# A change to a kernel

A Trainium2 kernel in Tile. Each change is traced through the code before it is run; then its result is given, and at the end why.

## The inputs

From the reference program:

~~~python
D_MODEL = 2048
BATCH = 1
SEQ = 256
DEPTH = 1
HEAD_DIM = 64
N_NSA_HEADS = D_MODEL // (2 * HEAD_DIM)
N_NSA_KV = N_NSA_HEADS // 4
NSA_HPG = N_NSA_HEADS // N_NSA_KV
N_SB_HEADS = D_MODEL // (4 * HEAD_DIM)
N_FOX_HEADS = D_MODEL // (4 * HEAD_DIM)
MIX_WIDTH = (N_NSA_HEADS + N_SB_HEADS + N_FOX_HEADS) * HEAD_DIM
CMP_LEN = 32
CMP_STRIDE = 16
SLC_LEN = 64
SLC_TOPK = 8
WINDOW = 512
Q_BLOCK = 128
N_GROUPS = 4
EXPERTS_PER_GROUP = 4
N_EXPERTS = N_GROUPS * EXPERTS_PER_GROUP
INNER_TOPK = 2
D_FF_EXPERT = D_MODEL // 8
ALPHA = (2 * DEPTH) ** 0.25
BETA_INIT = (8 * DEPTH) ** -0.25
EPS = 1e-5
NEG_BIG = -1e30
SEL_BONUS = 1e6
NSA_Q_W = N_NSA_HEADS * HEAD_DIM
NSA_KV_W = N_NSA_KV * HEAD_DIM
SB_W = N_SB_HEADS * HEAD_DIM
FOX_W = N_FOX_HEADS * HEAD_DIM
PROJ_SIZES = (NSA_Q_W, NSA_KV_W, NSA_KV_W, NSA_KV_W, NSA_KV_W, NSA_KV_W, NSA_KV_W, 3 * N_NSA_HEADS, SB_W, SB_W, SB_W, FOX_W, FOX_W, FOX_W, N_FOX_HEADS)
V_PARTS = (2, 4, 6, 10, 13)
F32 = jnp.float32
~~~

The reference program's inputs, by name, type and shape:

~~~text
x: float32 [1, 256, 2048]
w_in: float32 [1, 2048, 5688]
cmp_pos_k: float32 [1, 32, 64]
cmp_w1_k: float32 [1, 32, 64, 64]
cmp_w2_k: float32 [1, 64, 64]
cmp_pos_v: float32 [1, 32, 64]
cmp_w1_v: float32 [1, 32, 64, 64]
cmp_w2_v: float32 [1, 64, 64]
fox_forget_bias: float32 [1, 8]
norm_nsa: float32 [1, 1024]
norm_sb: float32 [1, 512]
norm_fox: float32 [1, 512]
w_out: float32 [1, 2048, 2048]
ln1_g: float32 [1, 2048]
ln1_b: float32 [1, 2048]
router_group_w: float32 [1, 2048, 4]
router_group_b: float32 [1, 4]
router_expert_w: float32 [1, 2048, 16]
router_expert_b: float32 [1, 16]
expert_w_gate: float32 [1, 16, 2048, 256]
expert_w_up: float32 [1, 16, 2048, 256]
expert_w_down: float32 [1, 16, 256, 2048]
ln2_g: float32 [1, 2048]
ln2_b: float32 [1, 2048]
~~~

## The kernel

This version passes the check below. Parts that the changes do not touch are left out, as marked.

~~~python
from contextlib import ExitStack
import numpy as np
import concourse.bacc as bacc
import concourse.bass as bass
import concourse.tile as tile
from concourse import mybir
from concourse._compat import with_exitstack
from concourse.bass_utils import run_bass_kernel_spmd
from concourse.masks import make_identity
F32 = mybir.dt.float32
F32R = mybir.dt.float32r
I32 = mybir.dt.int32
U32 = mybir.dt.uint32
# ... lines 14 to 16 left out
PSUM = bass.MemoryType.PSUM
DRAM = bass.MemoryType.DRAM
P = 128
T = 256
D = 2048
KT = D // P
HD = 64
NCMP = 15
NG = 4
EPG = 4
DFF = 256
ALPHA = 2.0 ** 0.25
EPS = 1e-5
# ... lines 30 to 32 left out
@with_exitstack
def kernel_body(
    ctx: ExitStack, tc: tile.TileContext,
    x, xT, wt, wn, ws, pos, w1, w2, foxb, gains, wo,
    ln1c, ln1r, rw, rb, egu, edn, ln2r, out,
):
    nc = tc.nc
    V, A, G, PE = nc.vector, nc.scalar, nc.gpsimd, nc.tensor
# ... lines 41 to 69 stand in the diff
    ones = cst.tile([P, P], F32, name="ones")
    V.memset(ones, 1.0)
    epsc = cst.tile([P, 1], F32, name="epsc")
    V.memset(epsc, EPS)
    big = ctx.enter_context(tc.tile_pool(name="big", bufs=1))
    hi_t = big.tile([P, KT * T], F32R, name="hi_t")
    lo_t = big.tile([P, KT * T], F32R, name="lo_t")
    full = big.tile([P, KT * T], F32, name="full")
    by_k = lambda t: t.rearrange("p (k n) -> p k n", k=KT)
    by_t = lambda t: t.rearrange("p (t n) -> p t n", t=2)
    psp = ctx.enter_context(tc.tile_pool(name="psp", bufs=2, space=PSUM))
    def ps_proj():
        return psp.tile([P, 512], F32, name="pj", bufs=2)
    def ps_s():
        return psp.tile([P, 512], F32, name="s", bufs=3)
    def ps_t():
        return psp.tile([P, 512], F32, name="t", bufs=2)
    def ps_o():
        return psp.tile([P, 512], F32, name="o", bufs=1)
# ... lines 89 to 123 stand in the diff
        pw0 = pctx.enter_context(tc.tile_pool(name="pw0", bufs=1))
        dist = pa.tile([P, 384], F32, name="dist")
        idist = pw0.tile([P, 384], I32, name="idist")
        G.iota(idist[:, 0:128], pattern=[[-1, 128]], base=0, channel_multiplier=1)
        G.iota(idist[:, 128:384], pattern=[[-1, 256]], base=128, channel_multiplier=1)
        G.tensor_copy(dist, idist)
        G.affine_select(out=dist[:, 0:128], in_=dist[:, 0:128], pattern=[[-1, 128]], base=0,
                        channel_multiplier=1, compare_op=ALU.is_ge, fill=FAR)
        G.affine_select(out=dist[:, 128:384], in_=dist[:, 128:384], pattern=[[-1, 256]], base=128,
                        channel_multiplier=1, compare_op=ALU.is_ge, fill=FAR)
        idc = pw0.tile([P, 2, 16], I32, name="idc")
        G.iota(idc, pattern=[[128, 2], [-16, 16]], base=-31, channel_multiplier=1)
        dc = pa.tile([P, 2, 16], F32, name="dc")
        G.tensor_copy(dc, idc)
        G.affine_select(out=dc, in_=dc, pattern=[[128, 2], [-16, 16]], base=-31,
                        channel_multiplier=1, compare_op=ALU.is_ge, fill=FAR)
        G.memset(dc[:, :, 15:16], FAR)
        bc = pa.tile([P, 2, 16, 16], F32, name="bc")
        for gp in range(2):
            for h in range(4):
                for half in range(2):
                    s = gp * 8 + h * 2 + half
                    head = (gp * 2 + half) * 4 + h
                    V.tensor_scalar(bc[:, :, s, :], dc, -SLOPE[head], NEG, op0=ALU.mult, op1=ALU.max)
        rowok = pa.tile([P, 2], F32, name="rowok")
        V.memset(rowok, 1.0)
        G.affine_select(out=rowok, in_=rowok, pattern=[[128, 2]], base=-31, channel_multiplier=1,
                        compare_op=ALU.is_ge, fill=0.0)
        lnc = pw0.tile([P, 2, KT], F32, name="lnc")
        nc.scalar.dma_start(lnc, ln1c)
        rwt = pw0.tile([P, KT, 32], F32, name="rwt")
        nc.scalar.dma_start(rwt, rw)
        rbt = pw0.tile([P, 20], F32, name="rbt")
        nc.scalar.dma_start(rbt, rb.to_broadcast([P, 20]))
        gw = cst.tile([P, KT, 32], F32, name="gw")
        bw = pw0.tile([P, KT, 32], F32, name="bw")
        V.tensor_tensor(gw, rwt, lnc[:, 0, :][:, :, None].to_broadcast([P, KT, 32]), op=ALU.mult)
        V.tensor_tensor(bw, rwt, lnc[:, 1, :][:, :, None].to_broadcast([P, KT, 32]), op=ALU.mult)
        crow = pw0.tile([P, 2, 32], F32, name="crow")
        V.tensor_reduce(crow[:, 0, :], gw.rearrange("p k e -> p e k"), axis=AX.X, op=ALU.add)
        V.tensor_reduce(crow[:, 1, :], bw.rearrange("p k e -> p e k"), axis=AX.X, op=ALU.add)
        cps = ps_t()
        PE.matmul(cps[:, 0:64], ones, crow.rearrange("p a b -> p (a b)"), start=True, stop=True)
        cc = cst.tile([P, 2, 20], F32, name="cc")
        V.tensor_copy(cc[:, 0, :], cps[:, 0:20])
        V.tensor_tensor(cc[:, 1, :], cps[:, 32:52], rbt, op=ALU.add)
        sum4 = cst.tile([P, 32], F32, name="sum4")
# ... lines 171 to 175 left out
        G.iota(ranki, pattern=[[-1, 16]], base=16, channel_multiplier=0)
        G.tensor_copy(rank, ranki)
        ut = cst.tile([P, P], F32, name="ut")
        G.affine_select(out=ut, in_=ones, pattern=[[1, P]], base=0, channel_multiplier=-1,
                        compare_op=ALU.is_gt, fill=0.0)
        sif = cst.tile([P, P], F32, name="sif")
        sii = pw0.tile([P, P], I32, name="sii")
        G.iota(sii, pattern=[[1, P]], base=1, channel_multiplier=0)
        G.tensor_copy(sif, sii)
        info = cst.tile([P, 2, 20], F32, name="info")
        tidi = pw0.tile([P, 2], I32, name="tidi")
        G.iota(tidi, pattern=[[128, 2]], base=1, channel_multiplier=1)
# ... lines 188 to 192 left out
        G.affine_select(out=blkm, in_=blkm, pattern=[[-16, 8]], base=0, channel_multiplier=1,
                        compare_op=ALU.is_ge, fill=0.0)
        G.affine_select(out=blkm, in_=blkm, pattern=[[16, 8]], base=15, channel_multiplier=-1,
                        compare_op=ALU.is_ge, fill=0.0)
# ... lines 197 to 201 left out
        with tc.tile_pool(name="pq", bufs=1) as pq:
            for kv in range(2):
# ... lines 204 to 222 left out
                hp = ps_s()
# ... lines 224 to 230 left out
                V.tensor_scalar(hx.rearrange("p (g n) -> p g n", g=4)[:, :, 0:NCMP],
                                hp[0:HD, 0:60].rearrange("p (g n) -> p g n", g=4), hb, None, op0=ALU.add)
                u = pq.tile([HD, 64], F32, name="u")
                c0 = float(np.sqrt(2.0 / np.pi))
                V.tensor_tensor(u, hx, hx, op=ALU.mult)
                V.tensor_scalar(u, u, 0.044715 * -2.0 * c0, -2.0 * c0, op0=ALU.mult, op1=ALU.add)
                V.tensor_tensor(u, u, hx, op=ALU.mult)
                V.tensor_scalar(u, u, 80.0, None, op0=ALU.min)
                A.activation(u, u, AF.Exp)
                V.tensor_scalar(u, u, 1.0, None, op0=ALU.add)
                V.reciprocal(u, u)
                hg = pq.tile([HD, 4, 16], F32, name="hg")
                V.tensor_tensor(hg.rearrange("p g n -> p (g n)"), u, hx, op=ALU.mult)
                if kv == 0:
                    kp = ps_s()
                    PE.matmul(kp[:, 0:64], w2k.rearrange("p a b -> p (a b)"), hg.rearrange("p g n -> p (g n)"),
                              start=True, stop=True)
                    kpv = kp[:, 0:64].rearrange("p (gp hf n) -> p gp hf n", gp=2, hf=2)
                    V.tensor_copy(KC[0:64, :, 0, 0:NCMP], kpv[0:64, :, 0, 0:NCMP])
                    V.tensor_copy(KC[64:128, :, 1, 0:NCMP], kpv[64:128, :, 1, 0:NCMP])
                else:
                    hr = pq.tile([HD, 4, 8, 16], F32, name="hr")
                    V.tensor_copy(hr, hg[:, :, None, :].to_broadcast([HD, 4, 8, 16]))
                    vp = ps_s()
                    for g in range(4):
                        PE.matmul(vp[:, g * HD:(g + 1) * HD], hr[:, g, :, :].rearrange("p a b -> p (a b)"),
                                  w2v, start=True, stop=True)
                    vpv = vp[:, 0:256].rearrange("p (gp hf d) -> p gp hf d", gp=2, hf=2)
                    for gp in range(2):
                        V.tensor_tensor(VZ[:, gp].rearrange("p (h hf) d -> p h hf d", hf=2),
                                        vpv[:, gp][:, None, :, :].to_broadcast([P, 4, 2, HD]),
# ... lines 262 to 275 stand in the diff
        gps = ps_t()
        for t in range(2):
            PE.transpose(gps[:, t * 48:t * 48 + 48], sm[0:48, t * P:t * P + P], ident[0:48, 0:48])
        gtf = gt.rearrange("p a b -> p (a b)")
        V.tensor_scalar(gtf, gps[:, 0:96], -1.0, 80.0, op0=ALU.mult, op1=ALU.min)
        A.activation(gtf, gtf, AF.Exp)
        V.tensor_scalar(gtf, gtf, 1.0, None, op0=ALU.add)
        V.reciprocal(gtf, gtf)
# ... lines 284 to 286 left out
        ff = slice(64, 72)
        lf = pq.tile([P, T], F32, name="lf")
        lx = pq.tile([P, T], F32, name="lx")
        V.tensor_scalar(lx[ff], sm[ff], fb[ff], None, op0=ALU.add)
        A.activation(lf[ff], lx[ff], AF.Abs)
        A.activation(lf[ff], lf[ff], AF.Exp, scale=-1.0)
        A.activation(lf[ff], lf[ff], AF.Ln, bias=1.0)
        V.scalar_tensor_tensor(lf[ff], lx[ff], 0.0, lf[ff], op0=ALU.min, op1=ALU.subtract)
# ... lines 295 to 297 left out
        V.tensor_tensor_scan(cT[ff], onesr[ff], lf[ff], 0.0, ALU.mult, ALU.add)
        cps = ps_t()
        for t in range(2):
            PE.transpose(cps[:, t * 8:t * 8 + 8], cT[ff, t * P:t * P + P], ident[ff, 64:72])
        cq = pa.tile([P, 2, 8], F32, name="cq")
        V.tensor_copy(cq.rearrange("p a b -> p (a b)"), cps[:, 0:16])
        cd = dram.tile([8, T], F32, name="cd")
        nc.scalar.dma_start(cd, cT[ff])
        pctx.close()
        pw = ctxa.enter_context(tc.tile_pool(name="pw", bufs=2))
        qT = pa.tile([P, 8, T], F32, name="qT")
        pcT = pa.tile([P, 2, T], F32, name="pcT")
        def proj_q(c):
            A.activation(qT[:, c, :], proj_T(), AF.Copy, scale=0.125)
        def compressed(gp):
            scv = ps_s()[:, 0:T].rearrange("p (t s n) -> p t s n", t=2, s=8)
# ... lines 314 to 350 left out
        yT, yTh, yTl = by_k(full), by_k(hi_t), by_k(lo_t)
# ... lines 352 to 359 left out
        def finish_group(c0, c1, ssq):
            ps = ps_t()
# ... lines 362 to 371 left out
        def transposes(blocks, k):
            tp = ps_t()
# ... lines 374 to 382 left out
        for c in range(8):
# ... lines 384 to 394 left out
            for half in range(2):
                head = (gp * 2 + half) * 4 + h
                bias = pw.tile([P, 384], F32, name="bias")
# ... lines 398 to 400 left out
                for t in range(2):
                    ks_ = slice(0, 128) if t == 0 else slice(128, 384)
                    for br in range(2):
# ... lines 404 to 407 left out
                        A.activation(pr[:, br, ks_], pr[:, br, ks_], AF.Exp, bias=mx[:, half, t, br:br + 1],
                                     scale=-1.0, accum_out=sm8[:, half, t, br:br + 1])
# ... lines 410 to 467 left out
        for p in range(4):
# ... lines 469 to 489 left out
            blocks = [[e[:, half * P:half * P + P], e[:, 256 + half * T:256 + half * T + P],
                       e[:, 256 + half * T + P:256 + half * T + T]] for half in range(2)]
# ... lines 492 to 496 left out
        for p in range(4):
            cb = pw.tile([P, 2, T], F32, name="cb")
            nc.scalar.dma_start(cb, cd[2 * p:2 * p + 2, :][None, :, :].to_broadcast([P, 2, T]))
            fbias = pw.tile([P, 2, 384], F32, name="bg", bufs=5)
            for half in range(2):
                hd = 2 * p + half
                for t in range(2):
                    w = P * (t + 1)
                    G.tensor_scalar(fbias[:, half, t * P:t * P + w], cb[:, half, 0:w], -1.0, cq[:, t, hd:hd + 1],
                                    op0=ALU.mult, op1=ALU.add)
            for sl in (slice(0, P), slice(T, T + P)):
                G.affine_select(out=fbias[:, :, sl], in_=fbias[:, :, sl], pattern=[[0, 2], [-1, P]], base=0,
# ... lines 509 to 514 left out
            pr = pw.tile([P, 2, 384], F32, name="bg", bufs=5)
            for half in range(2):
                for t in range(2):
                    ks_ = slice(0, 128) if t == 0 else slice(128, 384)
                    sin = s0[:, half * P:half * P + P] if t == 0 else s1[:, half * T:half * T + T]
                    V.tensor_tensor_reduce(pr[:, half, ks_], sin, fbias[:, half, ks_], -1.0, 3e38, ALU.add, ALU.min,
                                           mx[:, half, t:t + 1])
                    A.activation(pr[:, half, ks_], pr[:, half, ks_], AF.Exp, bias=mx[:, half, t:t + 1],
                                 scale=-1.0, accum_out=sm4[:, half, t:t + 1])
            V.reciprocal(sm4, sm4)
            for t in range(2):
                ks_ = slice(0, 128) if t == 0 else slice(128, 384)
                w = 128 if t == 0 else 256
                V.tensor_tensor(pr[:, :, ks_], pr[:, :, ks_], sm4[:, :, t:t + 1].to_broadcast([P, 2, w]), op=ALU.mult)
            blocks = [[pr[:, half, j * P:j * P + P] for j in range(3)] for half in range(2)]
# ... lines 530 to 539 stand in the diff
    xgp = ctx.enter_context(tc.tile_pool(name="xgp", bufs=1))
    xgh = xgp.tile([P, KT, T], F32R, name="xgh")
# ... lines 542 to 619 stand in the diff
        def first_max(src, n, name):
            m = pb.tile([P, 2], F32, name=name + "m")
            V.tensor_reduce(m, src, axis=AX.X, op=ALU.max)
            eq = pb.tile([P, 2, n], F32, name=name + "e")
            V.tensor_tensor(eq, src, b3(m, n), op=ALU.is_equal)
            V.tensor_tensor(eq, eq, rank[:, None, 0:n].to_broadcast([P, 2, n]), op=ALU.mult)
            r = pb.tile([P, 2], F32, name=name + "r")
            V.tensor_reduce(r, eq, axis=AX.X, op=ALU.max)
# ... lines 628 to 633 stand in the diff
        gwt = pb.tile([P, 2], F32, name="gwt")
        V.tensor_reduce(gwt, eg, axis=AX.X, op=ALU.add)
        V.reciprocal(gwt, gwt)
        pen = pb.tile([P, 2, 4], F32, name="pen")
        V.tensor_scalar(pen, og, 1.0, 1e30, op0=ALU.subtract, op1=ALU.mult)
        le = pb.tile([P, 2, 16], F32, name="le")
        v4 = lambda t_: t_.rearrange("p t (g e) -> p t g e", g=4)
        V.tensor_tensor(v4(le), v4(lex), pen[:, :, :, None].to_broadcast([P, 2, 4, 4]), op=ALU.add)
        m1, o1 = first_max(le, 16, "a")
        V.scalar_tensor_tensor(le, o1, -3e30, le, op0=ALU.mult, op1=ALU.add)
        m2, o2 = first_max(le, 16, "b")
        dd = pb.tile([P, 2], F32, name="dd")
        V.tensor_tensor(dd, m2, m1, op=ALU.subtract)
        A.activation(dd, dd, AF.Exp)
# ... lines 648 to 678 stand in the diff
        V.tensor_reduce(fl[:, 1:2], cn, axis=AX.X, op=ALU.max)
        V.tensor_copy(flagi, fl[:, 0:1])
# ... lines 681 to 711 stand in the diff
        nhalf = pm_.tile([P, 1], F32, name="nhalf")
        V.memset(nhalf, -0.5)
# ... lines 714 to 726 stand in the diff
            for j in range(2):
                PE.transpose(tp[:, j * P:j * P + P], hs[:, j * P:j * P + P], ident)
            hh = pm2.tile([P, 2, P], F32R, name="hh")
            hl = pm2.tile([P, 2, P], F32R, name="hl")
            tv = tp[:, 0:256].rearrange("p (a b) -> p a b", a=2)
# ... lines 732 to 803 stand in the diff
                cur = gate_up(xgh, xgl, slice(0, P),
# ... lines 805 to 812 stand in the diff
    c = np.ascontiguousarray
    a = lambda t: np.asarray(t)
    x, w, w_out = a(x)[0], a(w_in)[0], a(w_out)[0]
    def heads_first(t):
        return t.reshape((2, 2, 4, HD) + t.shape[1:]).swapaxes(1, 2).reshape(t.shape)
    def swap_cols(t):
        return heads_first(t.T).T
    nq = swap_cols(w[:, 0:1024])
# ... lines 821 to 824 left out
    def tpieces(m):
        n = m.shape[1] // P
        return [m[:, i * P:(i + 1) * P].reshape(KT, P, P).transpose(1, 0, 2) for i in range(n)]
# ... lines 828 to 832 left out
    wt = c(np.stack(chunks))
    wn = c(np.stack([m.reshape(4, 4, P, 512).transpose(0, 2, 1, 3)
                     for m in (np.concatenate([sv, wv], 1), sbv, fv)]))
    wsm = np.concatenate([ng, np.zeros((D, 16), w.dtype), ffw], 1).reshape(KT, P, 72).transpose(1, 0, 2)
# ... lines 837 to 840 left out
    gains = np.concatenate([heads_first(a(norm_nsa)[0]), a(norm_sb)[0], a(norm_fox)[0]]).reshape(KT, P).T
    wor = np.concatenate([heads_first(w_out[0:1024]), w_out[1024:]], 0)
    wo = wor.reshape(4, 4, P, 4, 512).transpose(3, 0, 2, 1, 4)
    ln1c = np.stack([a(t)[0].reshape(KT, P).T for t in (ln1_g, ln1_b)], 1)
    ln1r = np.stack([a(ln1_g)[0], a(ln1_b)[0]])
    ln2r = np.stack([a(ln2_g)[0], a(ln2_b)[0]])
    rw = np.concatenate([a(router_group_w)[0], a(router_expert_w)[0], np.zeros((D, 12), w.dtype)], 1)
    rw = rw.reshape(KT, P, 32).transpose(1, 0, 2)
    rb = np.concatenate([a(router_group_b), a(router_expert_b)], 1)
    egu = np.concatenate([a(expert_w_gate)[0], a(expert_w_up)[0]], 2).reshape(16, 4, 4, P, 512).transpose(0, 1, 3, 2, 4)
    edn = a(expert_w_down)[0].reshape(16, 2, P, 2, 1024).transpose(0, 3, 2, 1, 4)
    xT = x.T.reshape(KT, P, T).transpose(1, 0, 2)
# ... lines 853 to 863 left out
~~~

## The check

Each version is built for the chip and then run in the instruction-level simulator with its race detector on. The run must end, and the outputs must be finite and agree with the reference within bounds. A version can fail by a data race, a semaphore race, a deadlock, NaN or inf, wrong values, a read of memory that it has not written, or a refusal by the build. The simulator fills memory that was never written with NaN and refuses most reads of bytes that still belong to an earlier tile. Tile gives a tile its slot at its first write; tiles of one tag take their slots in the order in which the code first writes them, while other ready work may be reordered; a deadlock over slots is found when the kernel is built. The race detector takes semaphore waits and drains, with what follows from them, as order. Queue order serves between TensorE's matmuls and transposes, except in the row-tile case below; on another engine it does not order a compute instruction's write after an earlier compute instruction's read, whatever the distance. It also counts as data races, when nothing orders them, two engines on one PSUM bank and 32-partition quadrant, reads included; two matmuls from different row tiles of one tiling mode into one bank and quadrant; and two Pool instructions in which different Q7 cores both read or both write the same 16 partitions, the cores being counted from each operand's start partition. A wait on an engine's compute instruction covers its earlier compute instructions. Most reads of SBUF or PSUM bytes last written under another tensor's name are refused, padding included.

## Change 1, to the kernel above

~~~diff
--- before.py
+++ after.py
@@ -41,29 +41,39 @@
     cst = ctx.enter_context(tc.tile_pool(name="cst", bufs=1))
     wp = ctx.enter_context(tc.tile_pool(name="wp", bufs=3))
     dram = ctx.enter_context(tc.tile_pool(name="dram", bufs=1, space=DRAM))
-    nraw = [3]
-    rawb = []
+    ring = ["w"]
+    slots = {"w": lambda: wp.tile([P, 2048], F32, name="raw", bufs=5)}
     nld = [0]
     def load_piece(src, shape):
-        total = nraw[0] + (3 if rawb else 0)
-        pool, bufs = (wp, nraw[0]) if nld[0] % total < nraw[0] else (rawb[0], 3)
+        raw = slots[ring[nld[0] % len(ring)]]()
         nld[0] += 1
-        raw = pool.tile([P, 2048], F32, name="raw", bufs=bufs)
         n = int(np.prod(shape))
-        v = raw[:, :n]
-        if len(shape) == 2:
-            v = v.rearrange("p (a b) -> p a b", a=shape[0])
+        v = raw[:, :n].rearrange("p (a b) -> p a b", a=shape[0])
         nc.sync.dma_start(v, src)
-        return raw, n, shape
-    def split_piece(raw, n, shape):
-        hi = wp.tile([P, 2048], F32R, name="hi")
-        lo = wp.tile([P, 2048], F32R, name="lo")
-        A.activation(hi[:, :n], raw[:, :n], AF.Copy)
-        V.tensor_tensor(lo[:, :n], raw[:, :n], hi[:, :n], op=ALU.subtract)
-        r = lambda t: t[:, :n].rearrange("p (a b) -> p a b", a=shape[0])
-        return r(hi), r(lo)
+        return v
+    class Piece:
+        def __init__(self, src, shape, eng=None):
+            self.v, self.a, self.b, self.eng = load_piece(src, shape), shape[0], shape[1], eng
+            self.halves = []
+        def split(self):
+            i, m = len(self.halves), self.a // 2
+            n = m * self.b
+            hi = wp.tile([P, 1024], F32R, name="hi", bufs=4)
+            lo = wp.tile([P, 1024], F32R, name="lo", bufs=4)
+            r = lambda t: t[:, :n].rearrange("p (a b) -> p a b", a=m)
+            v = self.v[:, i * m:i * m + m, :]
+            A.activation(r(hi), v, AF.Copy)
+            (self.eng or V).tensor_tensor(r(lo), v, r(hi).bitcast(F32), op=ALU.subtract)
+            self.halves.append((r(hi), r(lo)))
+        def __getitem__(self, i):
+            m = self.a // 2
+            while len(self.halves) <= i // m:
+                self.split()
+            h, l = self.halves[i // m]
+            return h[:, i % m, :], l[:, i % m, :]
+    early = []
     def piece(src, shape):
-        return split_piece(*load_piece(src, shape))
+        return early.pop(0) if early else Piece(src, shape)
     A.preload_act_table_set("natural_log_exp_and_others")
     ident = cst.tile([P, P], F32, name="ident")
     make_identity(nc, ident)
@@ -89,35 +99,36 @@
     with tc.tile_pool(name="pa", bufs=1) as pa, \
             ExitStack() as ctxa:
         xh, xl = by_k(hi_t), by_k(lo_t)
-        w0 = load_piece(wt[0], (KT, P))
+        early.append(Piece(wt[0], (KT, P)))
         for q in range(4):
             dst = slice(q * 4, q * 4 + 4)
-            raw, n, shape = load_piece(xT[:, dst, :], (4, T))
-            rv = raw[:, :n].rearrange("p (a b) -> p a b", a=4)
+            rv = load_piece(xT[:, dst, :], (4, T))
             A.activation(xh[:, dst, :], rv, AF.Copy)
             V.tensor_tensor(xl[:, dst, :], rv, xh[:, dst, :], op=ALU.subtract)
         nt = [0]
         def proj_T():
-            h, l = split_piece(*w0) if nt[0] == 0 else piece(wt[nt[0]], (KT, P))
+            w = piece(wt[nt[0]], (KT, P))
             nt[0] += 1
             ps = ps_proj()
             o = ps[:, :T]
             for k in range(KT):
-                PE.matmul(o, h[:, k, :], xh[:, k, :], start=k == 0, stop=False)
-                PE.matmul(o, h[:, k, :], xl[:, k, :], start=False, stop=False)
-                PE.matmul(o, l[:, k, :], xh[:, k, :], start=False, stop=k == KT - 1)
+                h, l = w[k]
+                PE.matmul(o, h, xh[:, k, :], start=k == 0, stop=False)
+                PE.matmul(o, h, xl[:, k, :], start=False, stop=False)
+                PE.matmul(o, l, xh[:, k, :], start=False, stop=k == KT - 1)
             return o
         def proj_N(i, dst):
             pss = [ps_proj(), ps_proj()]
             for kq in range(4):
-                h, l = piece(wn[i, kq], (4, 512))
+                w = piece(wn[i, kq], (4, 512))
                 for k4 in range(4):
                     k = kq * 4 + k4
+                    h, l = w[k4]
                     for t in range(2):
                         ts = slice(t * P, t * P + P)
-                        PE.matmul(pss[t], xh[:, k, ts], h[:, k4, :], start=k == 0, stop=False)
-                        PE.matmul(pss[t], xl[:, k, ts], h[:, k4, :], start=False, stop=False)
-                        PE.matmul(pss[t], xh[:, k, ts], l[:, k4, :], start=False, stop=k == KT - 1)
+                        PE.matmul(pss[t], xh[:, k, ts], h, start=k == 0, stop=False)
+                        PE.matmul(pss[t], xl[:, k, ts], h, start=False, stop=False)
+                        PE.matmul(pss[t], xh[:, k, ts], l, start=False, stop=k == KT - 1)
             for t in range(2):
                 A.activation(dst[:, t, :], pss[t], AF.Copy)
         pctx = ExitStack()
@@ -262,14 +273,15 @@
                                         blkm.rearrange("p (h hf) -> p h hf", hf=2)[:, :, :, None].to_broadcast([P, 4, 2, HD]),
                                         op=ALU.mult)
         pctx = ExitStack()
-        wsh, wsl = piece(ws, (KT, 72))
+        wsp = piece(ws, (KT, 72))
         pq = pctx.enter_context(tc.tile_pool(name="pq2", bufs=1))
         sps = ps_proj()
         so = sps[0:72, :T]
         for k in range(KT):
-            PE.matmul(so, wsh[:, k, :], xh[:, k, :], start=k == 0, stop=False)
-            PE.matmul(so, wsh[:, k, :], xl[:, k, :], start=False, stop=False)
-            PE.matmul(so, wsl[:, k, :], xh[:, k, :], start=False, stop=k == KT - 1)
+            h, l = wsp[k]
+            PE.matmul(so, h, xh[:, k, :], start=k == 0, stop=False)
+            PE.matmul(so, h, xl[:, k, :], start=False, stop=False)
+            PE.matmul(so, l, xh[:, k, :], start=False, stop=k == KT - 1)
         sm = pq.tile([P, T], F32, name="sm")
         V.tensor_copy(sm[0:72, :], so)
         gt = pa.tile([P, 2, 48], F32, name="gt")
@@ -530,10 +542,8 @@
             pair_pv(blocks, FV, p, 12 + p, ssq, p == 0)
         finish_group(12, 16, ssq)
         split_y(12, 16)
-    x1d = dram.tile([T, D], F32, name="x1d")
     rt = ctx.enter_context(tc.tile_pool(name="rt", bufs=1))
     sidx = rt.tile([P, 5], U32, name="sidx")
-    gidx = rt.tile([P, 5], U32, name="gidx")
     gsl = rt.tile([P, 5, 20], F32, name="gsl")
     flagi = rt.tile([P, 1], I32, name="flagi")
     govi = rt.tile([P, 1], I32, name="govi")
@@ -542,78 +552,160 @@
     xgl = xgp.tile([P, KT, T], F32R, name="xgl")
     lng = xgp.tile([P, D], F32, name="lng")
     lnb = xgp.tile([P, D], F32, name="lnb")
-    S = xgp.tile([P, 2, 4, P], F32R, name="S")
+    S = xgp.tile([P, 2, 5, P], F32R, name="S")
+    rawb = ctx.enter_context(tc.tile_pool(name="rawb", bufs=3))
+    slots["r"] = lambda: rawb.tile([P, 2048], F32, name="raw")
+    slots["f"] = lambda: by_t(full)[:, 1, :]
+    ring[:] = "wwwwwrrr"
     nld[0] = 0
-    rawb.append(ctx.enter_context(tc.tile_pool(name="rawb", bufs=3)))
     def norm_rows(src):
         for i, t_ in enumerate((lng, lnb)):
             nc.scalar.dma_start(t_[0:1, :], src[i:i + 1, :])
             G.partition_broadcast(t_, t_[0:1, :], channels=P)
     x1h, x1l = by_t(hi_t), by_t(lo_t)
-    def gather(pair):
-        for k in range(0, KT, 2):
+    def gather(g0, g1, k0, k1, pin=True, act_lo=()):
+        w = (g1 - g0) * P
+        for k in range(k0, k1, 2):
             for src, dst, e in ((x1h, xgh, 0), (x1l, xgl, 1)):
                 ps = (ps_proj if e == 0 else ps_t)()
                 for j in range(2):
                     for t in range(2):
-                        m = PE.matmul(ps[:, j * T:j * T + T], src[:, t, (k + j) * P:(k + j + 1) * P],
-                                      S[:, t, 2 * pair:2 * pair + 2, :], start=t == 0, stop=t == 1)
-                        tc.keep_in_program_order(m)
-                d = dst[:, k:k + 2, :].rearrange("p a b -> p (a b)")
-                if e == 0:
-                    A.activation(d, ps, AF.Copy)
+                        m = PE.matmul(ps[:, j * w:j * w + w], src[:, t, (k + j) * P:(k + j + 1) * P],
+                                      S[:, t, g0:g1, :], start=t == 0, stop=t == 1)
+                        if pin:
+                            tc.keep_in_program_order(m)
+                d = dst[:, k:k + 2, 0:w]
+                pv = ps[:, 0:2 * w].rearrange("p (a b) -> p a b", a=2)
+                if e == 0 or k in act_lo:
+                    A.activation(d, pv, AF.Copy)
                 else:
-                    V.tensor_copy(d, ps)
+                    V.tensor_copy(d, pv)
+    def down_psum():
+        return [ps_s(), ps_s(), ps_s(), ps_o()]
+    def residual(dps, gi, c):
+        cs = slice(c * 512, c * 512 + 512)
+        for t in range(2):
+            PE.matmul(dps[c], S[:, t, gi, :], x1h[:, t, cs], start=t == 0, stop=False)
+            PE.matmul(dps[c], S[:, t, gi, :], x1l[:, t, cs], start=False, stop=False)
     with tc.tile_pool(name="pb", bufs=1) as pb, \
             tc.tile_pool(name="pb2", bufs=2) as pb2:
         norm_rows(ln1r)
         vt = by_t(full)
-        nc.scalar.dma_start(vt, x.rearrange("(t p) d -> p t d", p=P))
+        xv = x.rearrange("(t p) d -> p t d", p=P)
         bst = pb.tile([P, 2, 4, 6], F32, name="bst")
         lgp = [ps_s(), ps_o()]
-        for c in range(4):
+        mv = pb.tile([P, 2, 2], F32, name="mv")
+        rstd = pb.tile([P, 2], F32, name="rstd")
+        nmr = pb.tile([P, 2], F32, name="nmr")
+        L = pb.tile([P, 2, 20], F32, name="L")
+        def mix(mm, t, kq, w, k4s=range(4)):
+            for k4 in k4s:
+                k = kq * 4 + k4
+                h, l = w[k4]
+                ts = slice(t * P, t * P + P)
+                PE.matmul(mm[t], yTh[:, k, ts], h, start=k == 0, stop=False)
+                PE.matmul(mm[t], yTl[:, k, ts], h, start=False, stop=False)
+                PE.matmul(mm[t], yTh[:, k, ts], l, start=False, stop=k == KT - 1)
+        def row_sums(mm, t, c):
+            cs = slice(c * 512, c * 512 + 512)
+            V.scalar_tensor_tensor(vt[:, t, cs], vt[:, t, cs], ALPHA, mm[t], op0=ALU.mult, op1=ALU.add)
+            V.bn_stats(bst[:, t, c, :], vt[:, t, cs])
+        def row_turn(t, c):
+            tp = ps_t()
+            for j in range(4):
+                PE.transpose(tp[:, j * P:j * P + P], vt[:, t, c * 512 + j * P:c * 512 + j * P + P], ident)
+            return tp
+        def row_copy(tp):
+            vT = pb2.tile([P, 4, P], F32, name="vT")
+            A.activation(vT.rearrange("p a b -> p (a b)"), tp, AF.Copy)
+            return vT
+        def row_logits(vT, t, c):
+            for j in range(4):
+                PE.matmul(lgp[t][:, 0:20], vT[:, j, :], gw[:, c * 4 + j, 0:20],
+                          start=c + j == 0, stop=c + j == 6)
+        def row_stats(t):
+            V.bn_aggr(mv[:, t, :], bst[:, t, :, :])
+            A.activation(rstd[:, t:t + 1], mv[:, t, 1:2], AF.Ln, bias=epsc)
+            A.activation(rstd[:, t:t + 1], rstd[:, t:t + 1], AF.Exp, scale=-0.5)
+        def row_shift(t):
+            V.scalar_tensor_tensor(nmr[:, t:t + 1], mv[:, t, 0:1], -1.0, rstd[:, t:t + 1], op0=ALU.mult, op1=ALU.mult)
+        def logits(t):
+            V.scalar_tensor_tensor(L[:, t, :], cc[:, 0, :], nmr[:, t:t + 1], cc[:, 1, :], op0=ALU.mult, op1=ALU.add)
+            V.scalar_tensor_tensor(L[:, t, :], lgp[t][:, 0:20], rstd[:, t:t + 1], L[:, t, :], op0=ALU.mult, op1=ALU.add)
+        def n_norm(t, c):
+            vv = vt[:, t, c * 512:c * 512 + 512]
+            A.activation(vv, vv, AF.Identity, bias=nmr[:, t:t + 1], scale=rstd[:, t:t + 1])
+        def n_gain(t, c):
+            cs = slice(c * 512, c * 512 + 512)
+            V.tensor_tensor(vt[:, t, cs], vt[:, t, cs], lng[:, cs], op=ALU.mult)
+        def n_bias(t, c, eng=G):
+            cs = slice(c * 512, c * 512 + 512)
+            eng.tensor_tensor(vt[:, t, cs], vt[:, t, cs], lnb[:, cs], op=ALU.add)
+        def n_hi(t, c):
+            cs = slice(c * 512, c * 512 + 512)
+            A.activation(x1h[:, t, cs], vt[:, t, cs], AF.Copy)
+        def n_lo(t, c):
+            cs = slice(c * 512, c * 512 + 512)
+            V.tensor_tensor(x1l[:, t, cs], vt[:, t, cs], x1h[:, t, cs], op=ALU.subtract)
+        for c in range(3):
+            if c == 2:
+                nc.sync.dma_start(vt[:, :, 1536:2048], xv[:, :, 1536:2048])
             mm = [ps_proj() if c % 2 == 0 else ps_s() for _ in range(2)]
             for kq in range(4):
-                h, l = piece(wo[c, kq], (4, 512))
-                for k4 in range(4):
-                    k = kq * 4 + k4
-                    for t in range(2):
-                        ts = slice(t * P, t * P + P)
-                        PE.matmul(mm[t], yTh[:, k, ts], h[:, k4, :], start=k == 0, stop=False)
-                        PE.matmul(mm[t], yTl[:, k, ts], h[:, k4, :], start=False, stop=False)
-                        PE.matmul(mm[t], yTh[:, k, ts], l[:, k4, :], start=False, stop=k == KT - 1)
-            cs = slice(c * 512, c * 512 + 512)
+                w = piece(wo[c, kq], (4, 512))
+                if kq == 1:
+                    cs = slice(c * 512, c * 512 + 512)
+                    nc.sync.dma_start(vt[:, :, cs], xv[:, :, cs])
+                for t in range(2):
+                    mix(mm, t, kq, w)
             for t in range(2):
-                V.scalar_tensor_tensor(vt[:, t, cs], vt[:, t, cs], ALPHA, mm[t], op0=ALU.mult, op1=ALU.add)
-                V.bn_stats(bst[:, t, c, :], vt[:, t, cs])
-                tp = ps_t()
-                for j in range(4):
-                    PE.transpose(tp[:, j * P:j * P + P], vt[:, t, c * 512 + j * P:c * 512 + j * P + P], ident)
-                vT = pb2.tile([P, 4, P], F32, name="vT")
-                A.activation(vT.rearrange("p a b -> p (a b)"), tp, AF.Copy)
-                for j in range(4):
-                    PE.matmul(lgp[t][32 * j:32 * j + 32, 0:P], gw[:, c * 4 + j, :], vT[:, j, :],
-                              start=c == 0, stop=c == 3, tile_position=(0, 32 * j))
-        lg = pb2.tile([P, T], F32, name="vT")
-        for t in range(2):
-            V.tensor_copy(lg[:, t * P:t * P + P], lgp[t][:, 0:P])
-        l2p = ps_t()
-        for t in range(2):
-            PE.matmul(l2p[:, t * 32:t * 32 + 32], lg[:, t * P:t * P + P], sum4, start=True, stop=True)
-        mv = pb.tile([P, 2, 2], F32, name="mv")
-        for t in range(2):
-            V.bn_aggr(mv[:, t, :], bst[:, t, :, :])
-        rstd = pb.tile([P, 2], F32, name="rstd")
-        A.activation(rstd, mv[:, :, 1], AF.Ln, bias=epsc)
-        A.activation(rstd, rstd, AF.Exp, scale=-0.5)
-        nmr = pb.tile([P, 2], F32, name="nmr")
-        V.scalar_tensor_tensor(nmr, mv[:, :, 0], -1.0, rstd, op0=ALU.mult, op1=ALU.mult)
-        L = pb.tile([P, 2, 20], F32, name="L")
-        for t in range(2):
-            V.tensor_scalar(L[:, t, :], cc[:, 0, :], nmr[:, t:t + 1], None, op0=ALU.mult)
-            V.scalar_tensor_tensor(L[:, t, :], l2p[:, t * 32:t * 32 + 20], rstd[:, t:t + 1], L[:, t, :],
-                                   op0=ALU.mult, op1=ALU.add)
-            V.tensor_tensor(L[:, t, :], L[:, t, :], cc[:, 1, :], op=ALU.add)
+                row_sums(mm, t, c)
+                row_logits(row_copy(row_turn(t, c)), t, c)
+        order = tc.manual_schedule(engines={mybir.EngineType.PE, mybir.EngineType.DVE,
+                                            mybir.EngineType.Activation, mybir.EngineType.Pool})
+        order.__enter__()
+        mm = [ps_s(), ps_s()]
+        hl = [piece(wo[3, 0], (4, 512)), piece(wo[3, 1], (4, 512))]
+        mix(mm, 0, 0, hl[0])
+        hl.append(piece(wo[3, 2], (4, 512)))
+        mix(mm, 0, 1, hl[1])
+        mix(mm, 1, 0, hl[0])
+        hl.append(piece(wo[3, 3], (4, 512)))
+        mix(mm, 0, 2, hl[2])
+        mix(mm, 1, 1, hl[1])
+        ring[:] = "wwwwwrrrf"
+        nld[0] = 0
+        first = [Piece(egu[0, 0], (4, 512), eng=G)]
+        first[0].split()
+        mix(mm, 0, 3, hl[3])
+        row_sums(mm, 0, 3)
+        row_stats(0)
+        row_shift(0)
+        mix(mm, 1, 2, hl[2])
+        tp0 = row_turn(0, 3)
+        n_norm(0, 0)
+        n_norm(0, 1)
+        vT0 = row_copy(tp0)
+        n_norm(0, 2)
+        n_norm(0, 3)
+        mix(mm, 1, 3, hl[3], range(2))
+        row_logits(vT0, 0, 3)
+        mix(mm, 1, 3, hl[3], range(2, 4))
+        for c in range(4):
+            n_gain(0, c)
+            n_bias(0, c)
+        n_hi(0, 0)
+        row_sums(mm, 1, 3)
+        tp1 = row_turn(1, 3)
+        vT1 = row_copy(tp1)
+        row_stats(1)
+        n_lo(0, 0)
+        row_shift(1)
+        row_logits(vT1, 1, 3)
+        n_norm(1, 0)
+        n_norm(1, 1)
+        logits(0)
+        logits(1)
         lgr, lex = L[:, :, 0:4], L[:, :, 4:20]
         def b3(ap, n):
             return ap[:, :, None].to_broadcast([P, 2, n])
@@ -628,6 +720,62 @@
             V.tensor_tensor(eq, eq, b3(r, n), op=ALU.is_equal)
             return m, eq
         gm, og = first_max(lgr, 4, "g")
+        ogf = og.rearrange("p a b -> p (a b)")
+        pp = ps_s()
+        PE.matmul(pp[:, 0:8], ut, ogf, start=True, stop=False)
+        PE.matmul(pp[:, 4:8], ones, og[:, 0, :], start=False, stop=True)
+        cn = pb.tile([P, 4], F32, name="cn")
+        pm = pb.tile([P, 2, 4], F32, name="pm")
+        pm1 = pm.rearrange("p a b -> p (a b)")
+        def one_hots(g2):
+            for t in range(2):
+                V.tensor_tensor(S[:, t, g2:g2 + 2], pm[:, t, g2:g2 + 2][:, :, None].to_broadcast([P, 2, P]),
+                                sif[:, None, :].to_broadcast([P, 2, P]), op=ALU.is_equal)
+        n_gain(1, 0)
+        n_bias(1, 0)
+        V.scalar_tensor_tensor(pm1, pp[:, 0:8], 1.0, ogf, op0=ALU.add, op1=ALU.mult)
+        one_hots(0)
+        PE.matmul(pp[:, 8:12], ones, og[:, 0, :], start=True, stop=False)
+        PE.matmul(pp[:, 8:12], ones, og[:, 1, :], start=False, stop=True)
+        n_gain(1, 1)
+        n_bias(1, 1)
+        V.tensor_scalar(cn, pp[:, 8:12], 128.0, None, op0=ALU.is_gt)
+        n_hi(0, 1)
+        n_norm(1, 2)
+        n_hi(0, 2)
+        n_norm(1, 3)
+        n_hi(0, 3)
+        n_gain(1, 2)
+        n_bias(1, 2)
+        n_lo(0, 1)
+        n_gain(1, 3)
+        n_bias(1, 3)
+        n_hi(1, 0)
+        n_lo(1, 0)
+        n_hi(1, 1)
+        n_lo(0, 2)
+        n_lo(1, 1)
+        gather(0, 2, 0, 4, pin=False, act_lo=(2,))
+        n_hi(1, 2)
+        n_lo(0, 3)
+        n_lo(1, 2)
+        gather(0, 2, 4, 8, pin=False, act_lo=(6,))
+        n_hi(1, 3)
+        n_lo(1, 3)
+        dps = down_psum()
+        residual(dps, 0, 0)
+        gather(0, 2, 8, 12, pin=False)
+        residual(dps, 0, 1)
+        residual(dps, 0, 2)
+        gather(0, 2, 12, 16, pin=False, act_lo=(14,))
+        residual(dps, 0, 3)
+        one_hots(2)
+        first.append(Piece(egu[0, 1], (4, 512)))
+        first[0].split()
+        first[1].split()
+        first[1].split()
+        early += first
+        order.__exit__(None, None, None)
         eg = pb.tile([P, 2, 4], F32, name="eg")
         V.tensor_tensor(eg, lgr, b3(gm, 4), op=ALU.subtract)
         A.activation(eg, eg, AF.Exp)
@@ -648,31 +796,16 @@
         wa = pb.tile([P, 2], F32, name="wa")
         V.tensor_scalar(wa, dd, 1.0, None, op0=ALU.add)
         V.reciprocal(wa, wa)
-        V.tensor_tensor(wa, wa, gwt, op=ALU.mult)
+        V.scalar_tensor_tensor(wa, wa, 1.0 / ALPHA, gwt, op0=ALU.mult, op1=ALU.mult)
         V.tensor_tensor(dd, dd, wa, op=ALU.mult)
         V.tensor_tensor(o1, o1, b3(wa, 16), op=ALU.mult)
         V.tensor_tensor(o2, o2, b3(dd, 16), op=ALU.mult)
         V.tensor_tensor(info[:, :, 0:16], o1, o2, op=ALU.add)
-        pp = ps_t()
-        PE.matmul(pp[:, 0:4], ut, og[:, 0, :], start=True, stop=True)
-        PE.matmul(pp[:, 4:8], ut, og[:, 1, :], start=True, stop=False)
-        PE.matmul(pp[:, 4:8], ones, og[:, 0, :], start=False, stop=True)
-        PE.matmul(pp[:, 8:12], ones, og[:, 0, :], start=True, stop=False)
-        PE.matmul(pp[:, 8:12], ones, og[:, 1, :], start=False, stop=True)
-        pm = pb.tile([P, 2, 4], F32, name="pm")
-        pm1 = pm.rearrange("p a b -> p (a b)")
-        V.scalar_tensor_tensor(pm1, pp[:, 0:8], 1.0, og.rearrange("p a b -> p (a b)"), op0=ALU.add, op1=ALU.mult)
-        for t in range(2):
-            V.tensor_tensor(S[:, t], pm[:, t, :][:, :, None].to_broadcast([P, 4, P]),
-                            sif[:, None, :].to_broadcast([P, 4, P]), op=ALU.is_equal)
         po = pb.tile([P, 2], F32, name="po")
         V.tensor_reduce(po, pm, axis=AX.X, op=ALU.max)
         V.tensor_scalar(po, po, -128.0, None, op0=ALU.add)
-        SO = pb2.tile([P, 2, P], F32, name="vT")
         for t in range(2):
-            V.tensor_scalar(SO[:, t, :], sif, po[:, t:t + 1], None, op0=ALU.is_equal)
-        cn = pb.tile([P, 4], F32, name="cn")
-        V.tensor_scalar(cn, pp[:, 8:12], 128.0, None, op0=ALU.is_gt)
+            V.tensor_scalar(S[:, t, 4, :], sif, po[:, t:t + 1], None, op0=ALU.is_equal)
         fl = pb.tile([P, 2], F32, name="fl")
         V.tensor_reduce(fl[:, 0:1], cn, axis=AX.X, op=ALU.max)
         V.tensor_tensor(cn, cn, rank[:, 12:16], op=ALU.mult)
@@ -681,31 +814,6 @@
         V.tensor_scalar(fl[:, 1:2], fl[:, 1:2], -1.0, 4.0, op0=ALU.mult, op1=ALU.add)
         V.tensor_scalar(fl[:, 1:2], fl[:, 1:2], 3.0, None, op0=ALU.min)
         V.tensor_copy(govi, fl[:, 1:2])
-        gp_ = ps_t()
-        for g in range(5):
-            for t in range(2):
-                lt = S[:, t, g, :].bitcast(F32) if g < 4 else SO[:, t, :]
-                PE.matmul(gp_[:, g * 20:g * 20 + 20], lt, info[:, t, :], start=t == 0, stop=t == 1)
-        V.tensor_copy(gsl.rearrange("p a b -> p (a b)"), gp_[:, 0:100])
-        ti = pb.tile([P, 5], F32, name="ti")
-        V.tensor_scalar(ti, gsl[:, :, 16], -1.0, 0.0, op0=ALU.add, op1=ALU.max)
-        V.tensor_copy(gidx, ti)
-        tz = pb.tile([P, 5], F32, name="tz")
-        V.tensor_scalar(tz, gsl[:, :, 16], 0.0, 4096.0, op0=ALU.is_equal, op1=ALU.mult)
-        V.tensor_tensor(tz, tz, ti, op=ALU.add)
-        V.tensor_copy(sidx, tz)
-        for c in range(4):
-            cs = slice(c * 512, c * 512 + 512)
-            for t in range(2):
-                vv = vt[:, t, cs]
-                A.activation(vv, vv, AF.Identity, bias=nmr[:, t:t + 1], scale=rstd[:, t:t + 1])
-                V.tensor_tensor(vv, vv, lng[:, cs], op=ALU.mult)
-                G.tensor_tensor(vv, vv, lnb[:, cs], op=ALU.add)
-                A.activation(x1h[:, t, cs], vv, AF.Copy)
-                V.tensor_tensor(x1l[:, t, cs], vv, x1h[:, t, cs], op=ALU.subtract)
-        for t in range(2):
-            nc.scalar.dma_start(x1d[t * P:t * P + P, :], vt[:, t, :])
-        gather(0)
     with tc.tile_pool(name="pm", bufs=1) as pm_, \
             tc.tile_pool(name="pm2", bufs=2) as pm2:
         norm_rows(ln2r)
@@ -714,13 +822,14 @@
         def gate_up(xh_, xl_, sl, srcs, gate):
             gu = ps_proj()
             for kq in range(4):
-                h, l = piece(srcs[kq], (4, 512))
+                w = piece(srcs[kq], (4, 512))
                 for k4 in range(4):
                     k = kq * 4 + k4
-                    PE.matmul(gu, xh_[:, k, sl], h[:, k4, :], start=k == 0, stop=False)
-                    PE.matmul(gu, xl_[:, k, sl], h[:, k4, :], start=False, stop=False)
-                    PE.matmul(gu, xh_[:, k, sl], l[:, k4, :], start=False, stop=k == KT - 1)
-            hs = pm2.tile([P, DFF], F32, name="hs")
+                    h, l = w[k4]
+                    PE.matmul(gu, xh_[:, k, sl], h, start=k == 0, stop=False)
+                    PE.matmul(gu, xl_[:, k, sl], h, start=False, stop=False)
+                    PE.matmul(gu, xh_[:, k, sl], l, start=False, stop=k == KT - 1)
+            hs = pm_.tile([P, DFF], F32, name="hs")
             A.activation(hs, gu[:, 0:DFF], AF.Silu)
             V.scalar_tensor_tensor(hs, hs, gate, gu[:, DFF:512], op0=ALU.mult, op1=ALU.mult)
             tp = ps_t()
@@ -732,72 +841,80 @@
             A.activation(hh, tv, AF.Copy)
             V.tensor_tensor(hl, tv, hh.bitcast(F32), op=ALU.subtract)
             return hh, hl
-        def down(hh, hl, srcs, dps, first, last):
+        def down(hh, hl, srcs, dps, last):
             for half in range(2):
-                h, l = piece(srcs[half], (2, 1024))
-                for c2 in range(2):
-                    o = dps[half * 2 + c2]
-                    cs = slice(c2 * 512, c2 * 512 + 512)
-                    for k in range(2):
-                        PE.matmul(o, hh[:, k, :], h[:, k, cs], start=first and k == 0, stop=False)
-                        PE.matmul(o, hl[:, k, :], h[:, k, cs], start=False, stop=False)
-                        PE.matmul(o, hh[:, k, :], l[:, k, cs], start=False, stop=last and k == 1)
-        def down_psum():
-            return [ps_s(), ps_s(), ps_s(), ps_o()]
-        def second_norm(dps, xr, gi):
+                w = piece(srcs[half], (2, 1024))
+                for k in range(2):
+                    h, l = w[k]
+                    for c2 in range(2):
+                        o = dps[half * 2 + c2]
+                        cs = slice(c2 * 512, c2 * 512 + 512)
+                        PE.matmul(o, hh[:, k, :], h[:, cs], start=False, stop=False)
+                        PE.matmul(o, hl[:, k, :], h[:, cs], start=False, stop=False)
+                        PE.matmul(o, hh[:, k, :], l[:, cs], start=False, stop=last and k == 1)
+        def second_norm(dps, gi):
+            xr = by_t(full)[:, 0, :]
             st = pm2.tile([P, 4, 6], F32, name="st")
             for c in range(4):
-                cs = slice(c * 512, c * 512 + 512)
-                V.scalar_tensor_tensor(xr[:, cs], xr[:, cs], ALPHA, dps[c], op0=ALU.mult, op1=ALU.add)
-                V.bn_stats(st[:, c, :], xr[:, cs])
+                V.bn_stats(st[:, c, :], dps[c])
             mv2 = pm2.tile([P, 2], F32, name="mv2")
             V.bn_aggr(mv2, st)
-            V.tensor_scalar(mv2[:, 1:2], mv2[:, 1:2], EPS, None, op0=ALU.add)
+            V.tensor_scalar(mv2[:, 1:2], mv2[:, 1:2], EPS / (ALPHA * ALPHA), None, op0=ALU.add)
             rs2 = pm2.tile([P, 2], F32, name="rs2")
             G.tensor_tensor(rs2[:, 0:1], mv2[:, 1:2], nhalf, op=ALU.pow)
             V.scalar_tensor_tensor(rs2[:, 1:2], mv2[:, 0:1], -1.0, rs2[:, 0:1], op0=ALU.mult, op1=ALU.mult)
             for c in range(4):
                 cs = slice(c * 512, c * 512 + 512)
-                A.activation(xr[:, cs], xr[:, cs], AF.Identity, bias=rs2[:, 1:2], scale=rs2[:, 0:1])
-                V.tensor_tensor(xr[:, cs], xr[:, cs], lng[:, cs], op=ALU.mult)
-                G.tensor_tensor(xr[:, cs], xr[:, cs], lnb[:, cs], op=ALU.add)
+                A.activation(xr[:, cs], dps[c], AF.Identity, bias=rs2[:, 1:2], scale=rs2[:, 0:1])
+                last = gi == NG - 1
+                (V if last else G).tensor_tensor(xr[:, cs], xr[:, cs], lng[:, cs], op=ALU.mult)
+                (V if last and c > 1 else G).tensor_tensor(xr[:, cs], xr[:, cs], lnb[:, cs], op=ALU.add)
             G.indirect_dma_start(out=out, out_offset=bass.IndirectOffsetOnAxis(ap=sidx[:, gi:gi + 1], axis=0),
                                  in_=xr, in_offset=None, bounds_check=T - 1, oob_is_err=False)
-        def rows(gi):
-            xr = by_t(full)[:, gi % 2, :]
-            G.indirect_dma_start(out=xr, out_offset=None, in_=x1d,
-                                 in_offset=bass.IndirectOffsetOnAxis(ap=gidx[:, gi:gi + 1], axis=0))
-            return xr
         def run_expert(i):
             g, e = divmod(i, EPG)
             return gate_up(xgh, xgl, slice(g % 2 * P, g % 2 * P + P), [egu[i, kq] for kq in range(4)],
                            gsl[:, g, i:i + 1])
+        def gates(gs):
+            gp_ = ps_t()
+            for g in gs:
+                for t in range(2):
+                    PE.matmul(gp_[:, g * 20:g * 20 + 20], S[:, t, g, :].bitcast(F32), info[:, t, :],
+                              start=t == 0, stop=t == 1)
+            V.tensor_copy(gsl[:, gs[0]:gs[-1] + 1, :].rearrange("p a b -> p (a b)"),
+                          gp_[:, gs[0] * 20:gs[-1] * 20 + 20])
+        gates([0])
         nxt = run_expert(0)
+        gates([1, 2, 3, 4])
+        ti = pm_.tile([P, 5], F32, name="ti")
+        V.tensor_scalar(ti, gsl[:, :, 16], -1.0, 0.0, op0=ALU.add, op1=ALU.max)
+        tz = pm_.tile([P, 5], F32, name="tz")
+        V.tensor_scalar(tz, gsl[:, :, 16], 0.0, 4096.0, op0=ALU.is_equal, op1=ALU.mult)
+        V.tensor_tensor(tz, tz, ti, op=ALU.add)
+        V.tensor_copy(sidx, tz)
         for i in range(16):
             g, e = divmod(i, EPG)
             cur = nxt
             if i == 7:
-                gather(1)
+                gather(2, 4, 0, KT)
             if i < 15:
                 nxt = run_expert(i + 1)
-            if e == 0:
+            if e == 0 and g > 0:
                 dps = down_psum()
-                xr = rows(g)
-            down(*cur, [edn[i, hf] for hf in range(2)], dps, e == 0, e == EPG - 1)
+                for c in range(4):
+                    residual(dps, g, c)
+            down(*cur, [edn[i, hf] for hf in range(2)], dps, e == EPG - 1)
             if e == EPG - 1:
-                second_norm(dps, xr, g)
+                second_norm(dps, g)
         flag = nc.values_load(flagi[0:1, 0:1], min_val=0, max_val=1)
         with tc.If(flag > 0):
             gov = nc.values_load(govi[0:1, 0:1], engines=[mybir.EngineType.SP], min_val=0, max_val=NG - 1)
-            xr = rows(4)
-            for k in range(KT):
-                tp = ps_t()
-                PE.transpose(tp[:, 0:P], xr[:, k * P:k * P + P], ident)
-                A.activation(xgh[:, k, 0:P], tp[:, 0:P], AF.Copy)
-                V.tensor_tensor(xgl[:, k, 0:P], tp[:, 0:P], xgh[:, k, 0:P].bitcast(F32), op=ALU.subtract)
+            gather(4, 5, 0, KT)
             go = pm2.tile([P, EPG], F32, name="go")
             V.tensor_reduce(go, gsl[:, 4, 0:16].rearrange("p (g e) -> p e g", g=NG), axis=AX.X, op=ALU.add)
             dps = down_psum()
+            for c in range(4):
+                residual(dps, 4, c)
             egv = egu.rearrange("(g e) q p a b -> g e q p (a b)", g=NG)
             edv = edn.rearrange("(g e) q p a b -> g e q p (a b)", g=NG)
             for e in range(EPG):
@@ -805,8 +922,8 @@
                               [egv[bass.ds(gov, 1), e, kq].rearrange("o p (a b) -> p (o a) b", a=4) for kq in range(4)],
                               go[:, e:e + 1])
                 down(*cur, [edv[bass.ds(gov, 1), e, hf].rearrange("o p (a b) -> p (o a) b", a=2) for hf in range(2)],
-                     dps, e == 0, e == EPG - 1)
-            second_norm(dps, xr, 4)
+                     dps, e == EPG - 1)
+            second_norm(dps, 4)
 def kernel(x, w_in, cmp_pos_k, cmp_w1_k, cmp_w2_k, cmp_pos_v, cmp_w1_v, cmp_w2_v, fox_forget_bias,
            norm_nsa, norm_sb, norm_fox, w_out, ln1_g, ln1_b, router_group_w, router_group_b,
            router_expert_w, router_expert_b, expert_w_gate, expert_w_up, expert_w_down, ln2_g, ln2_b):
~~~

### Trace

1. Diff, in order.
   - Loader: tag `raw` gets 5 slots. `hi` and `lo` become [P,1024] with `bufs=4`. `Piece` splits in halves on demand; `early` queues pieces.
   - Projections: `proj_T`, `proj_N` and the `ws` product take halves by `w[k]`.
   - Routing buffers: `x1d` and `gidx` go; `S` grows to five groups; `ring` gains `rawb` slots, later the slot `f` (`full`, second half).
   - `gather` takes group and k ranges; `residual` and `down_psum` are hoisted.
   - Output projection: columns 0 to 2 loop over `mix`; column 3 is written out under `tc.manual_schedule` for PE, DVE, Activation and Pool. Logits go straight into `lgp[t][:, 0:20]`.
   - Routing: `pp` moves to tag `s`; one-hots and gathers move forward.
   - Experts: the residual comes through PSUM, gates use `S[:, t, 4]`, and `second_norm` reads `dps`.

2. Shapes of the halves. `wt` gives m=8, 8*128=1024; `ws` 8*72=576; (4,512) gives 2*512=1024; (2,1024) gives 1*1024. All fit [P,1024]. `h[:, i % m, :]` gives the intended row. The subtract reads `r(hi).bitcast(F32)` in SBUF, so Pool as `eng` touches no PSUM.

3. Does `early.pop(0)` hand out the right piece? `wt[0]` is queued, and `proj_T` with `nt[0] == 0` asks for it. The first `piece` call lies in left-out lines (204 to 222 probably), so its order is not visible; the old `w0` served the same first `proj_T` call.

4. Space. wp before: 3*8192*3 = 73728. After: 5*8192 + 8*4096 = 73728. Late phase: `big` 49152, wp 73728, xgp 16384*2+8192*2+5120 = 54272, rawb 24576, together 201728. Printed cst tiles are about 4672 and rt 512, giving 206912. The pb phase adds pb2 4096 and about 1344, so 212352. The pm phase adds hs 1024, hh and hl 4096, and about 480 of small tiles, so 212512. The usable space is about 208 KiB = 212992. The old pm phase had S smaller by 1024, hs larger by 1024, `gidx` of 32 and no `ti`/`tz` of 64, so the new one is about 32 bytes above it. Left-out cst lines could hold small tiles, but the estimate fits.

5. PSUM flags. `row_logits` starts only at c=0, j=0 and stops at c+j=6, that is c=3, j=3; each `lgp[t]` has its own bank. `pp[:, 0:8]` starts once, then `pp[:, 4:8]` accumulates with start=False onto set bits. `pp[:, 8:12]` starts later and clears bits, not data, as the Trainium skill's PSUM page states, and the first group has already finished adding. `residual` opens `dps[c]` with start at t=0, and `down` uses `start=False` throughout, so the sums join.

6. Tag `s` has 3 slots. `lgp[0]` holds one; column 1's `mm` takes the other two; column 3's `mm` reuses them after `row_sums` of column 1. `pp` gets a slot after `row_sums(mm, 0, 3)`, and `down_psum` comes after `logits` and the read into `cn`. No cycle there.

7. Now tags `hi` and `lo` with 4 slots, by hand, in column 3. Each (4,512) piece needs two slots of each tag.
   - `mix(mm, 0, 0, hl[0])`: hl0 halves take slots 0 and 1.
   - `mix(mm, 0, 1, hl[1])`: hl1 halves take slots 2 and 3.
   - `mix(mm, 1, 0, hl[0])`: last reads of hl0; slots 0 and 1 become free.
   - `mix(mm, 0, 2, hl[2])`: hl2 halves take 0 and 1.
   - `mix(mm, 1, 1, hl[1])`: last reads of hl1; 2 and 3 become free.
   - `first[0].split()`: half 0 of `egu[0, 0]` takes slot 2. Its readers are the first matmuls of `gate_up`, long after `order.__exit__`.
   - `mix(mm, 0, 3, hl[3])`: at k4=0, hl3 half 0 takes slot 3. At k4=2, `w[2]` calls `split` again, and the write of `r(hi)` needs a fifth slot.

8. Could a slot be free at that point? hl2 in slots 0 and 1 is read again by `mix(mm, 1, 2, hl[2])`, which stands after `mix(mm, 0, 3, hl[3])`, `row_sums(mm, 0, 3)` and `row_shift(0)`. Slot 2 waits for the expert. Slot 3 is hl3 half 0, read again by `mix(mm, 1, 3, hl[3], range(2))`, later still. So all four are live, and live = 2 (hl2) + 1 (first) + 1 (hl3), with one more asked for.

9. Could the scheduler bring `mix(mm, 1, 2, hl[2])` ahead? The two row halves accumulate into different banks, so data alone would allow it. The block is entered with `tc.manual_schedule(engines={mybir.EngineType.PE, ...})`, whose name and engine set indicate that PE keeps the written order. Then PE's k4=2 matmul of `mix(mm, 0, 3, ...)` waits for ACT's copy of hl3 half 1; that copy waits for a slot released by PE's later `mix(mm, 1, 2, ...)`; PE cannot reach that. The cycle closes. `lo` on VectorE has the same count.

10. Could the Pool split escape the tag? `eng=G` only changes who writes `lo`; `hi` and `lo` still come from `wp.tile(... bufs=4)`. ACT writes `hi` for `first[0]` before hl3's, in code order, so hl3 cannot overtake it within the tag. That closes the escape.

11. Remaining places. After the block, first[0] and first[1] hold four halves in all, exactly the four slots. Slot `f` is first used at load index 8, the first `edn` piece, after the last read of `vt[:, 1]` in `n_lo(1, 3)`; `second_norm` uses only the first half of `full`. `S[:, t, 4]` is written before `gates([1, 2, 3, 4])` reads it. `residual` reads `x1h` and `x1l` after `n_lo(1, 3)`. `S` is written for groups 0 and 1 by `one_hots(0)` before the first gather. These hold.

12. Weighing: the slot cycle follows from the printed counts wherever PE's order is held, and it is met when the kernel is built, before any value is computed. The only doubt is how strictly `manual_schedule` binds the order. The expected outcome is a deadlock over the `hi`/`lo` slots in column 3.

Verdict before the run: it deadlocks (chance of passing: 13 in 100).

### Result

The version deadlocked.

~~~text
DeadlockException: Deadlock detected!
Tile raw_5073 (needed by I-5074, InstDMACopy from kernel.py::52) is waiting for a slot of tag 'raw' (without tag= or offset=, a tile's tag is its name) of pool 'wp' (bufs=5); all of that tag's slots are held by raw_4509, raw_4774, raw_4883, raw_4905, raw_4954.
Tile raw_5020 (needed by I-5021, InstDMACopy from kernel.py::52) is waiting for a slot of tag 'raw' (without tag= or offset=, a tile's tag is its name) of pool 'rawb' (bufs=3); all of that tag's slots are held by raw_4475, raw_4976, raw_4998.
Tile hi_4525 (needed by I-4527, InstActivation from kernel.py::65) is waiting for a slot of tag 'hi' (without tag= or offset=, a tile's tag is its name) of pool 'wp' (bufs=4); all of that tag's slots are held by hi_4477, hi_4487, hi_4511, hi_4515.
If the tiles on a line above must be live at the same time, raise bufs= for their tag or give some of them another tag.
  line 977, in kernel: with tile.TileContext(nc) as tc:
~~~

## Trying a fix

Steps 7 to 9 found it. hi_4477 and hi_4487 are the halves of `hl[2]`, hi_4511 is `first[0]`, and hi_4515 and the refused hi_4525 are those of `hl[3]`. Both raw lines follow from this stall. Only the early expert half can wait: a fifth buffer pair would add 8192 bytes.

~~~diff
--- before.py
+++ after.py
@@ -677,5 +677,4 @@
         nld[0] = 0
         first = [Piece(egu[0, 0], (4, 512), eng=G)]
-        first[0].split()
         mix(mm, 0, 3, hl[3])
         row_sums(mm, 0, 3)
@@ -689,4 +688,5 @@
         n_norm(0, 2)
         n_norm(0, 3)
+        first[0].split()
         mix(mm, 1, 3, hl[3], range(2))
         row_logits(vT0, 0, 3)
~~~

With `hl[2]` in two slots, `hl[3]` now takes the two that `hl[1]` left. `mix(mm, 1, 2, hl[2])` then frees two before `first[0].split()` asks for one, and the three later splits find one free and two released by `mix(mm, 1, 3, ...)`. No buffer grows. The load stays early. The risk is a second fault behind the deadlock. Chance of passing: 72 in 100.

The patched version passed the check.

The run confirms that the build now orders all instructions and the outputs agree, though not on a chip. The patch cures the cycle, giving up only the early place of the first expert split; its load stays. "Only the early expert half can wait" is false: `mix(mm, 1, 2, hl[2])` could instead stand before `mix(mm, 0, 3, hl[3])`, whose second half would then wait for a slot that `hl[2]` leaves.

## Why change 1 failed

The rule comes from how Tile gives out slots: tiles of one tag get them in the order of their first writes and hold them until their last use, so tiles that must be live together need a slot each. Before the change each column's piece was split whole, and both row halves read it before the next piece. Column 3 interleaves the row halves over several pieces, so `hl[2]` still holds two slots while `hl[3]` asks for two, and the early split of `first[0]` holds one of the two that were left. The interleaving alone fits in four slots, as the patched version shows.

On a chip. The build stops while the instructions are being ordered, so no program exists and nothing reaches a chip.

The trace in hindsight. The forecast was right, and by the real cause. Steps 7 to 10 decided it, and they hold. Step 1's summary slips: `residual` is new in this change and only `down_psum` is hoisted. Step 9 rested on a guess, that `manual_schedule` holds TensorE to the written order; the result is consistent with that and settles step 12's doubt. Step 3 rested on left-out lines, and step 4's total could not be complete, since some constant tiles may stand in left-out lines, as that step says. Step 11's remaining places stand unchanged in the patched version, which passed. The stuck `raw` tiles were not named in the trace.

To carry over. When a prefetch is split early inside a hand-ordered block, count the live tiles of its tag at every later first write. Where they fill all the slots, check that at least one holder's last use can finish without anything that waits for that write; on an engine whose order is fixed, that use must stand before that write and before the first reader of the new tile, where these are on the same engine.
